# A change to a kernel

A Trainium2 kernel in raw Bass. Each change is traced through the code before it is run; then its result is given, and at the end why.

## The inputs

From the reference program:

~~~python
D_MODEL = 1024
BATCH = 1
SEQ = 128
DEPTH = 1
DEC_BATCH = 1
DEC_SEQ = 512
PAST_LEN = 128
GRID_W = 64
CONV_WIDTH = D_MODEL // 2
DN_HEADS = 4
DN_DK = (D_MODEL // 2) // DN_HEADS
DN_DV = (D_MODEL // 2) // DN_HEADS
DN_KEY = DN_HEADS * DN_DK
DN_VAL = DN_HEADS * DN_DV
CHUNK = 64
D_FF = 2816
N_MOD = 9
EPS = 1e-6
PROJ_DIM = 3 * CONV_WIDTH + 2 * DN_KEY + 2 * DN_VAL + 4 * DN_HEADS
SPLITS = [CONV_WIDTH, 2 * CONV_WIDTH, 3 * CONV_WIDTH,
          3 * CONV_WIDTH + 2 * DN_KEY + DN_VAL,
          3 * CONV_WIDTH + 2 * DN_KEY + 2 * DN_VAL]
kernel_name = "hybrid_conv_gdn_macaron_diffusion_step"
_drawn_inputs = setup_inputs
def setup_inputs(seed: int = 0) -> dict:
    key = jax.random.key(seed)
    ks = jax.random.split(key, 24)
    nrm = lambda k, shape, s: jax.random.normal(k, shape, jnp.float32) * s
    gain = lambda k, shape: 1.0 + 0.02 * jax.random.normal(k, shape, jnp.float32)
    dt = jnp.exp(jax.random.uniform(ks[15], (DEPTH, 2, DN_HEADS), jnp.float32,
                                    np.log(1e-3), np.log(1e-1)))
    return {
        "x_prompt": nrm(ks[0], (BATCH, SEQ, D_MODEL), 1.0),
        "x_sample": nrm(ks[1], (DEC_BATCH, DEC_SEQ, D_MODEL), 1.0),
        "state_dn_fwd": nrm(ks[2], (DEC_BATCH, DEPTH, DN_HEADS, DN_DK, DN_DV), 1.0),
        "state_dn_bwd": nrm(ks[3], (DEC_BATCH, DEPTH, DN_HEADS, DN_DK, DN_DV), 1.0),
        "c": nrm(ks[4], (DEC_BATCH, D_MODEL), 1.0),
        "c_ctx": nrm(ks[5], (D_MODEL,), 1.0),
        "w_ada": nrm(ks[6], (DEPTH, D_MODEL, N_MOD * D_MODEL), 0.5 * D_MODEL ** -0.5),
        "b_ada": nrm(ks[7], (DEPTH, N_MOD * D_MODEL), 0.02),
        "norm_ffn1": gain(ks[8], (DEPTH, D_MODEL)),
        "w_ffn1_in": nrm(ks[9], (DEPTH, D_MODEL, 2 * D_FF), D_MODEL ** -0.5),
        "w_ffn1_out": nrm(ks[10], (DEPTH, D_FF, D_MODEL), D_FF ** -0.5),
        "norm_mix": gain(ks[11], (DEPTH, D_MODEL)),
        "w_mix_in": nrm(ks[12], (DEPTH, D_MODEL, PROJ_DIM), D_MODEL ** -0.5),
        "conv_w": nrm(ks[13], (DEPTH, 3, CONV_WIDTH), 3 ** -0.5),
        "dn_conv_w": nrm(ks[14], (DEPTH, 3, 2 * DN_KEY + DN_VAL), 3 ** -0.5),
        "dn_a_log": jnp.log(jax.random.uniform(ks[16], (DEPTH, 2, DN_HEADS), jnp.float32, 1.0, 16.0)),
        "dn_dt_bias": dt + jnp.log(-jnp.expm1(-dt)),
        "dn_norm": gain(ks[17], (DEPTH, DN_DV)),
        "w_mix_out": nrm(ks[18], (DEPTH, CONV_WIDTH + DN_VAL, D_MODEL), (CONV_WIDTH + DN_VAL) ** -0.5),
        "norm_ffn2": gain(ks[19], (DEPTH, D_MODEL)),
        "w_ffn2_in": nrm(ks[20], (DEPTH, D_MODEL, 2 * D_FF), D_MODEL ** -0.5),
        "w_ffn2_out": nrm(ks[21], (DEPTH, D_FF, D_MODEL), D_FF ** -0.5),
        "norm_final": gain(ks[22], (D_MODEL,)),
    }
def setup_inputs(seed=0):
    import zlib
    import numpy as np
    out = dict(_drawn_inputs(seed))
    spreads = {}
    factors = {'state_dn_bwd': 2.887,
     'norm_ffn1': 8.0,
     'dn_norm': 64.0,
     'norm_ffn2': 21.738,
     'norm_final': 7.935}
    for name, (base, spread) in spreads.items():
        noise = np.random.default_rng([zlib.crc32(name.encode()), seed]).standard_normal(out[name].shape)
        drawn = base * np.exp(spread * noise) if base else spread * noise
        out[name] = __import__('jax').numpy.asarray(drawn.astype(out[name].dtype))
    for name, factor in factors.items():
        out[name] = (out[name] * factor).astype(out[name].dtype)
    return out
~~~

## The kernel

This version passes the check below. Parts that the changes do not touch are left out, as marked.

~~~python
from contextlib import ExitStack
import numpy as np
import concourse.bass as bass
from concourse import mybir
F32 = mybir.dt.float32
F32R = mybir.dt.float32r
BF16 = mybir.dt.bfloat16
ALU = mybir.AluOpType
ACT = mybir.ActivationFunctionType
P = 128
D = 1024
KD = D // P
# ... lines 13 to 24 left out
HEADS = 4
# ... lines 26 to 30 left out
BS = 16
# ... lines 32 to 34 left out
GROUPS_DN = 2 * NC
HPL = BPC * (BS * P + BS)
PREP0 = 11
# ... lines 38 to 43 left out
U_MI = U_F1O + 3 * KD
U_MO = U_MI + 28
# ... lines 46 to 51 left out
A_MI = A_F1O + KD
A_MO = A_MI + 28
# ... lines 54 to 62 left out
NCONST = C_ROW + 8
# ... lines 64 to 84 left out
def hybrid_layer(nc, x_prompt, x_sample, state_f, state_b, c, c_ctx, w_ada, b_ada, norm1, w1i, w1o, norm_mix,
# ... lines 86 to 88 left out
    with ctx:
        sem = lambda name: ctx.enter_context(nc.semaphore(name))
        place = {"at": 16512}
        def sb(name, shape, dt, at=None):
            size = int(np.prod(shape[1:])) * (2 if dt == BF16 else 4)
            if at is None:
                at = place["at"]
                place["at"] += (size + 31) // 32 * 32
            return nc.alloc_sbuf_tensor_at(name, shape, dt, offset=at)
        x = sb("x", [P, KD, T], F32)
        at_h = place["at"]
        h_hi = sb("h_hi", [P, KD, T + 2], F32R)
        h_lo = sb("h_lo", [P, KD, T + 2], F32R)
        at_g = place["at"]
# ... lines 103 to 119 left out
        ident = sb("ident", [P, P], F32)
# ... lines 121 to 139 left out
        B = 4 * T
# ... lines 141 to 160 left out
        Xm = sb("Xm", [P, HEADS, P], F32, at=at_g + 36 * B + 2048)
# ... lines 162 to 166 left out
        rows = sb("rows", [P, 8], F32, at=off)
# ... lines 168 to 173 left out
        spots = [at_g + 24 * B + 2048 * i for i in range(10)]
        per = lambda name: [sb(f"{name}{d}", [P, HEADS, P], F32, at=spots.pop(0)) for d in range(2)]
        DT = per("DT")
        Erow, LTp, QKp, qgp = per("Erow"), per("LTp"), per("QKp"), per("qgp")
        spots = [at_g + 20 * B + 2048 * i for i in range(2)]
        kep = per("kep")
        sub = {name: sb("sub_" + name, [P, BS, BS], F32, at=at_g + 32 * B + 1024 * i)
               for i, name in enumerate(("u", "n", "x", "xt", "tmp", "mask"))}
        x_of = (sub["x"], sub["x"], sb("sub_x2", [P, BS, BS], F32, at=at_ssq))
# ... lines 183 to 195 stand in the diff
        keep = lambda name, n: nc.dram_tensor(name, [NC, 2, n], F32).ap()
        d_lt = nc.dram_tensor("d_lt", [(NC + 1) // 2, 2 * HEADS * HPL], F32).ap()
        d_qk, d_qg, d_ke = keep("d_qk", P * CW), keep("d_qg", P * CW), keep("d_ke", P * CW)
        d_sel = nc.dram_tensor("d_sel", [(NC + 1) // 2, 2 * 4 * P * HEADS * BS], F32).ap()
# ... lines 200 to 204 left out
        w3_hi = sb("w3_hi", [P, KD * P], F32R, at=at_h + 6 * 4 * (T + 2) + 16)
        w3_lo = sb("w3_lo", [P, KD * P], F32R, at=at_h + 4 * (KD + 6) * (T + 2) + 16)
# ... lines 207 to 241 left out
        ps = [ctx.enter_context(nc.psum_tensor(f"ps{i}", [P, 512], F32)) for i in range(8)]
# ... lines 243 to 251 left out
        in_wab, in_tri, in_lev = in_x[0:3]
        WAB_IN, TRI_IN, LEV_IN, S_IN = 16 + 16, 16 + 80, 16 + 48, 16 + 16
# ... lines 254 to 256 left out
        hi_ready, lo_ready, mm_done = sem("hi_ready"), sem("lo_ready"), sem("mm_done")
# ... lines 258 to 282 left out
        cc_rdy, u_rdy, uc_rdy, y_rdy, z_rdy = (sem(n) for n in ("cc_rdy", "u_rdy", "uc_rdy", "y_rdy", "z_rdy"))
        wab_h, wab_rdy, ab_mm, ab_ev = (sem(n) for n in (
            "wab_h", "wab_rdy", "ab_mm", "ab_ev"))
        tok_tr, tok_evA, tok_evB = sem("tok_tr"), sem("tok_evA"), sem("tok_evB")
# ... lines 287 to 290 left out
        x_mm, xm_rdy, tr_mm, tt_mm, t_rdy, lev_rdy = (sem(n) for n in (
            "x_mm", "xm_rdy", "tr_mm", "tt_mm", "t_rdy", "lev_rdy"))
        t0_rdy, r0_rdy = (lambda n: (lev_rdy, 7 * n + 1)), (lambda n: (lev_rdy, 7 * n + 3))
        q_rdy, nt_rdy = (lambda n, i: (lev_rdy, 7 * n + 4 + i)), (lambda n, m: (lev_rdy, 7 * n + (2, 6, 7)[m]))
        re_rdy, rc_rdy, eq_rdy, e_rdy, wa_rdy, wc_rdy, ls_rdy = (sem(n) for n in (
# ... lines 296 to 303 left out
        xg_rdy, y_tr, y_ev, y_fin, out_done = (sem(n) for n in (
            "xg_rdy", "y_tr", "y_ev", "y_fin", "out_done"))
# ... lines 306 to 336 left out
        def _(sp):
# ... lines 338 to 385 left out
            def load_pair(f, s, q, cols):
                for b in range(2):
                    dst = raw_of(f, s, q)[:, b, :].rearrange("p (k f) -> p k f", k=KD)
# ... lines 389 to 418 left out
            def pack(b):
# ... lines 420 to 423 left out
                for d in range(2):
                    for odd in range(2):
                        p0 = 64 * d + m * odd
# ... lines 427 to 543 left out
            for t in range(NC):
                sp.wait_ge(*((y_fin, 1), (y_ev, KD + 1), (y_fin, 2), (y_ev, KD + 3), (y_fin, 3))[t])
                dst = y_prompt[0] if t == 0 else y_sample[0, (t - 1) * P:t * P, :]
# ... lines 547 to 549 left out
        def _(pe):
# ... lines 551 to 566 left out
            def acc_wait(a_half, slot):
                if not (isinstance(a_half, int) and a_half == 0):
                    pe.wait_ge(acc_free[slot], a_half)
# ... lines 570 to 635 left out
            def first_pair():
# ... lines 637 to 658 left out
                for s in range(2):
# ... lines 660 to 666 left out
                    last.then_inc(mm_done, 1)
            def swiglu_in(i, u0, a0, after=(lambda: None, lambda: None)):
                for b in range(2):
                    acc_wait(a0 // 2 + i, b)
# ... lines 671 to 676 left out
            for s in range(3):
                for half in range(2):
                    one, two = ada_steps(s, half)
# ... lines 680 to 695 left out
            def seven(f, s, q):
                X, Y, Z, W = xyzw[q]
# ... lines 698 to 700 left out
                if early:
                    acc_wait(A_OUT[f] // 2 - 2 + (1 if first else 2), 0)
# ... lines 703 to 709 left out
                if early:
                    acc_wait(A_OUT[f] // 2 - 2 + (1 if first else 2), 1)
# ... lines 712 to 744 left out
            def swiglu_out(u0, a0, g0, g_hi, g_lo, before=lambda j: None, after=lambda j: None, upto=KD):
                for j in range(upto):
                    s = j % 2
                    before(j)
                    acc_wait(a0 // 2 + j // 2, s)
# ... lines 750 to 754 left out
            hs = lambda t, h: t[:, h * P:h * P + P]
# ... lines 756 to 800 left out
            def tokens(t):
                if t == 0:
                    pe.wait_ge(qs_rdy, 12)
                    for d in range(2):
                        pe.wait_ge(dt_rdy[d], NC)
                for isv in range(2):
                    if t > 0:
                        pe.wait_ge((tok_evA, tok_evB)[isv], t)
                    for h in range(HEADS):
                        last = pe.transpose(ps[5 if isv else 4 if t < 2 else 1][:, h * P:h * P + P],
                                            qkv[:, (8 if isv else 4) + h, t * P:t * P + P], ident[:, :])
                    last.then_inc(tok_tr, 1)
            bank = [[ps[4 * d + i] for i in range(4)] for d in range(2)]
            x_bank, u_bank, t_bank = ps[3], ps[7], ps[0]
            def level_x(n, m):
                pe.wait_ge(*nt_rdy(n, m))
                if m == 0:
                    pe.wait_ge(*t0_rdy(n))
                else:
                    pe.wait_ge(t_rdy, 2 * n + m)
# ... lines 821 to 829 stand in the diff
            acc_wait(A_MI // 2, 1)
            unit(U_MI + 1, 1, KD, h_hi, h_lo, 1)
            spread(1)
            for n in range(2, 28):
                if n == 2:
                    unit(U_MI + n, 0, KD, h_hi, h_lo, 2)
                else:
                    acc_wait(A_MI // 2 + n // 2, n % 2)
# ... lines 838 to 844 stand in the diff
                        i = HEADS * t + n - 3
                        last = pe.matmul(ps[4][:, i:i + 1], ss[:, n - 3, t * P:t * P + P], ones[:, :], start=True, stop=True)
                    last.then_inc(ssm, 1)
                if n == 7:
                    pe.wait_ge(wab_rdy, 1)
                    pe.wait_ge(ss_rdy, 1)
                    for k in range(KD):
                        for i, m in enumerate((h_hi, h_lo)):
# ... lines 853 to 871 left out
                if 0 <= g + 1 < GROUPS_DN:
                    row(*divmod(g + 1, 2))
                if n == 25:
                    tokens(0)
                if n == 26:
                    tokens(1)
                    for d in range(2):
# ... lines 879 to 903 stand in the diff
                if n == 1:
                    pe.wait_ge(in_s[d], S_IN)
                for h in range(HEADS):
                    last = pe.matmul(hs(bank[d][1], h), ke[d][:, h, :], s_in[:, h, :], start=True, stop=True)
                last.then_inc(w_mm[d], 1)
            def v_product(n, d):
                pe.wait_ge(wa_rdy, 2 * n + d + 1)
                pe.wait_ge(wc_rdy, 2 * n + d + 1)
# ... lines 912 to 917 left out
            def s_product(n, d):
                pe.wait_ge(vn_rdy[d], n + 1)
                pe.wait_ge(kg_rdy[d], n + 1)
                for h in range(HEADS):
                    last = pe.matmul(hs(bank[d][1], h), kg[d][:, h, :], VN[d][:, h, :], start=True, stop=True)
                last.then_inc(s_mm[d], 1)
            def o_product(n, d, half):
                s_in = s_of(n, d)
                pe.wait_ge(vn_rdy[d], n + 1)
                pe.wait_ge(in_qk[d], 16 * (2 * n + 1))
                if n > 0:
                    pe.wait_ge(o_read[d], n - d)
                for h in range(2 * half, 2 * half + 2):
                    if n == 0:
                        last = pe.matmul(hs(bank[0][2], h), VN[d][:, h, :], QK[d][:, h, :], start=d == 0 and h == 0, stop=d == 1,
                                         skip_group_check=True)
                    else:
                        last = pe.matmul(hs(bank[d][2], h), VN[d][:, h, :], QK[d][:, h, :], start=True, stop=False)
                    if n > 0:
                        last = pe.matmul(hs(bank[d][2], h), s_in[:, h, :], qg[d][:, h, :], start=False, stop=True)
                if half == 1:
                    last.then_inc(o_mm[d], 1)
            def o_squares(i):
                pe.wait_ge(oq_rdy, HEADS + i + 1)
                if i == 0:
                    pe.wait_ge(wa_rdy, 2 * NC)
# ... lines 944 to 960 left out
            for n in range(-1, NC):
                nx, more = n + 1, n < NC - 1
# ... lines 963 to 968 left out
                if n == NC - 1:
                    o_squares(0)
                    for d in range(2):
# ... lines 972 to 990 stand in the diff
                        w_product(nx, 0, s_of(nx, 0))
                    else:
                        tokens(3)
                    turn_r(nx, 1)
                    if n >= 0:
                        w_product(nx, 1, s_of(nx, 1))
                    else:
                        tokens(4)
                    level_x(nx, 2)
# ... lines 1000 to 1006 left out
            def pair_tile(k, wait=None, units=(0, 1)):
# ... lines 1008 to 1010 left out
                for s in units:
# ... lines 1012 to 1016 left out
                    if k == KD - 1:
                        last.then_inc(mm_done, 1)
            def mix_out(j):
                s = 2 if j == 2 else j % 2
                pe.wait_ge(lo_ready, U_MO + j + 1)
# ... lines 1022 to 1028 left out
                last.then_inc(mm_done, 1)
            o_squares(2)
            pe.wait_ge(lo_ready, U_MO + 2)
# ... lines 1032 to 1046 left out
            for j in range(2, KD):
                if j > 2:
                    acc_wait(A_MO // 2 + j // 2, j % 2)
                mix_out(j)
            acc_wait(A_F2I // 2, 0)
            unit(U_F2I, 0, KD, h_hi, h_lo, 0, h_wait=lambda k: (h_rdy, 2 * KD + k + 1))
            sum_squares(2)
            acc_wait(A_F2I // 2, 1)
            unit(U_F2I + 1, 1, KD, h_hi, h_lo, 1, between=lambda k: spread(2) if k == 3 else None)
            unit(U_F2I + 2, 0, KD, h_hi, h_lo, 2)
            acc_wait(A_F2I // 2 + 1, 1)
# ... lines 1058 to 1071 left out
            def part(u, slot, to, t0, t1, k0, k1, start, stop):
# ... lines 1073 to 1078 left out
                last.then_inc(mm_done, 1)
# ... lines 1080 to 1085 left out
            acc_wait(A_F2O // 2 + 3, 1)
# ... lines 1087 to 1089 left out
            acc_wait(A_F2O // 2 + 4, 0)
# ... lines 1091 to 1101 left out
        def _(act):
            def split_hi(u, slot, kt, u_half, first=False):
                act.wait_ge(w_in[slot], 16 * u_half + 16)
                if not first:
                    act.wait_ge(mm_done, u - 1)
                nc.scalar.activation(w_hi[:, slot, 0:kt * P], w_raw[:, slot, 0:kt * P], ACT.Copy
                                     ).then_inc(hi_ready, 1)
            act.dma_start(ident[:, :], consts[:, C_ID:C_ID + P]).then_inc(in_id, 16)
# ... lines 1110 to 1124 left out
            nc.scalar.activation(vec[:, :], ps[0][:, 0:NROWS], ACT.Copy).then_inc(vec_rdy, 1)
            nc.scalar.activation(bada[:, :], ps[0][:, P:P + 9 * KD], ACT.Copy).then_inc(vec_rdy, 1)
            act.wait_ge(misc_set, 5)
            act.wait_ge(sq_rdy, NC)
            nc.scalar.activation(rms[:, :], rms[:, :], ACT.Sqrt, bias=eps[:, :], scale=1.0 / D).then_inc(rt_rdy, 1)
# ... lines 1130 to 1138 left out
            def ada_out(n, width):
# ... lines 1140 to 1142 left out
                nc.scalar.activation(ada_r[:, 0:width], adap[:, 0:width], ACT.Copy).then_inc(ada_row, 1)
# ... lines 1144 to 1147 left out
            def spread_out(m):
                act.wait_ge(sum_mm, 2 * m + 1)
                nc.scalar.activation(rinv[:, 0:4 * P], ps[4][:, :], ACT.Copy)
                nc.scalar.activation(rinv[:, 4 * P:T], ps[5][:, 0:P], ACT.Copy).then_inc(r_rdy, 1)
            def gained_hi(m, k):
                act.wait_ge(gain_rdy, 1 + k // 4 if m == 0 else 4)
                for i, t0, t1 in GROUPS:
                    last = nc.scalar.activation(h_hi[:, k, t0:t1], x[:, k, t0:t1], ACT.Identity,
                                                scale=gain[:, m, k, i:i + 1])
# ... lines 1157 to 1181 left out
            def normed(f, k):
                act.wait_ge(*n_rdy(f, k))
                for i, t0, t1 in GROUPS:
                    last = nc.scalar.activation(hf[:, k, t0:t1], xn[k % 2][:, t0:t1], ACT.Identity,
                                                scale=gain[:, 2 * f, k, i:i + 1], bias=mod[:, 6 * KD * f + k, i:i + 1])
                last.then_inc(vhi, 1)
            def part_hi(f, i, v, src):
                if i < 4:
                    act.wait_ge(*tsum(f, i))
                nc.scalar.activation(v[0][:, :, :], src, ACT.Copy).then_inc(vhi, 1)
# ... lines 1192 to 1204 left out
            def operand_hi(s, p, w, src):
                nc.scalar.activation(w[0][:, :], src, ACT.Copy).then_inc(oh_rdy, 1)
# ... lines 1207 to 1222 left out
            def seven(f, s, q, prep=True, before_c11=lambda: None):
                X, Y, Z, W = xyzw[q]
# ... lines 1225 to 1231 left out
                nc.scalar.activation(p1, X, ACT.Copy).then_inc(act_ev, 1)
                hi_last(f, s, q, ((mm_done, U_OUT[f]),) * 2 if first else ((pr_done, 7 * s - 1), (pr_done, 7 * s)))
                if first:
                    part_hi(f, 5, B21, hf[:, 4:KD, 0:TH])
                    part_hi(f, 6, B22, hf[:, 4:KD, TH:T])
                    for i in range(2):
                        act.wait_ge(*tl_rdy(f, 4))
                        nc.scalar.activation(B11[i][:, :, :], b11_g[i][:, :, :].bitcast(F32), ACT.Copy).then_inc(vhi, 1)
# ... lines 1240 to 1247 left out
            def halve_hi(f, k):
# ... lines 1249 to 1253 left out
                nc.scalar.activation(g2_hi[:, k, :], g32[:, k, :], ACT.Copy).then_inc(gh_rdy, 1)
# ... lines 1255 to 1312 left out
            flat = lambda t: t[:, :, :].rearrange("p h j -> p (h j)")
# ... lines 1314 to 1317 left out
            def tok(t):
                act.wait_ge(tok_tr, 2 * t + 1)
                if t == 0:
                    act.wait_ge(st_lt, 16 * NC)
                    for d in range(2):
                        act.wait_ge(st_qk[d], 16 * (3 * NC - 2))
                nc.scalar.activation(ktok[:, t, :], ps[4 if t < 2 else 1][:, :], ACT.Copy).then_inc(tok_evA, 1)
            def x_out(n, m):
# ... lines 1326 to 1332 stand in the diff
                return last
            for n in range(28):
                evicted = (acc_free[n % 2], A_MI // 2 + n // 2 + 1)
                if n == 4:
                    act.wait_ge(in_wab, WAB_IN)
                    nc.scalar.activation(wab_2[:, :, 0, :], wab[:, :, :], ACT.Copy).then_inc(wab_h, 1)
# ... lines 1339 to 1347 left out
                if n == PREP0:
                    act.wait_ge(dve_g, 2)
                    nc.scalar.activation(gsm["gl"][:, :, :, :], gsm["gt"][:, :, :, :], ACT.Exp)
                    nc.scalar.activation(gsm["kgs"][:, :, :, :], gsm["t2"][:, :, :, :], ACT.Exp).then_inc(act_g, 1)
                if n == 26:
                    tok(0)
# ... lines 1354 to 1359 stand in the diff
                    act.wait_ge(row_rdy[d], m + 1)
                    if m > 1:
                        act.wait_ge(qg_rdy[d], m - 1)
                    nc.scalar.activation(flat(Erow[d]), ps[4 + d][:, :], ACT.Exp).then_inc(erow_rdy[d], 1)
                g -= 1
                if 0 <= g < GROUPS_DN:
# ... lines 1366 to 1379 left out
                if n < CONV0:
# ... lines 1381 to 1384 left out
                    biased(cc, ACT.Identity).then_inc(pb_rdy, 1)
# ... lines 1386 to 1388 left out
                    nc.scalar.activation(cv[:, :], cc[:, :], ACT.Identity, scale=tap).then_inc(cv_rdy, 1)
# ... lines 1390 to 1394 left out
                elif n >= Z_0:
# ... lines 1396 to 1399 left out
                    nc.scalar.activation(zs[:, k, :], zs[:, k, :], ACT.Copy, scale=vec[:, R_DNN:R_DNN + 1]
                                         ).then_inc(z_rdy, 1)
                elif n % 3 == 0:
                    act.wait_ge(*evicted)
                    if n == CONV0:
                        act.wait_ge(uc_rdy, 12)
# ... lines 1406 to 1428 stand in the diff
                    "p (h j) -> p h j", h=HEADS), ACT.Copy).then_inc(o_read[d], 1)
            def first_state(d):
                act.wait_ge(s_mm[d], 1)
                nc.scalar.activation(flat(Sb[d]), ps[4 * d + 1][:, :], ACT.Copy).then_inc(s_rdy[d], 1)
# ... lines 1433 to 1437 left out
            act.wait_ge(in_lev, LEV_IN)
            for n in range(-1, NC):
                nx = n + 1
# ... lines 1441 to 1451 stand in the diff
                        tok(3)
                    if n > 0 and o_first(n, 0):
                        o_out(n, 0)
                    if n == 3:
                        split_hi(U_MO, 0, KD, U_MO // 2)
                    t_out(nx, 1)
                    if n < 0:
                        tok(4)
                    w_out(nx)
                    x_out(nx, 2)
# ... lines 1462 to 1472 left out
                if n in (1, 2):
                    act.wait_ge(y_rdy, 4)
                    for k in (2 * n - 2, 2 * n - 1):
                        nc.scalar.activation(yc_hi[:, k, :], yc[:, k, :], ACT.Copy).then_inc(yh_rdy, 1)
# ... lines 1477 to 1488 left out
            act.wait_ge(w_in[0], 16 * ((U_MO + 2) // 2) + 16)
            nc.scalar.activation(w3_hi[:, :], w_raw[:, 0, :], ACT.Copy).then_inc(hi_ready, 1)
# ... lines 1491 to 1524 left out
            def scale_x(j, t0=0, t1=T):
                if j > 1:
                    act.wait_ge(y_tr, j - 1)
                nc.scalar.activation(xg[:, j % 2, t0:t1], x[:, j, t0:t1], ACT.Identity,
                                     scale=vec[:, R_NF + j:R_NF + j + 1]).then_inc(xg_rdy, 1)
            def copy_y(j):
                act.wait_ge(y_tr, j + 1)
                nc.scalar.activation(yo[:, 0:4, j * P:j * P + P], ps[6][:, :].rearrange("p (t f) -> p t f", t=4), ACT.Copy)
                nc.scalar.activation(yo[:, 4, j * P:j * P + P], ps[7][:, 0:P], ACT.Copy).then_inc(y_ev, 1)
            def copy_last(i, t0, t1, bank):
                act.wait_ge(y_tr, KD + i)
                nc.scalar.activation(yo[:, t0:t1, P * (KD - 1):], bank[:, 0:(t1 - t0) * P].rearrange(
                    "p (t f) -> p t f", t=t1 - t0), ACT.Copy).then_inc(y_ev, 1)
# ... lines 1538 to 1541 left out
            def scale_row(i, t):
                act.wait_ge(r_rdy, 7 + i)
                act.wait_ge(y_ev, KD + 2 * i)
                nc.scalar.activation(yo[:, t, :], yo[:, t, :], ACT.Copy, scale=rfin[:, t:t + 1]).then_inc(y_ev, 1)
# ... lines 1546 to 1570 left out
        def _(dve):
# ... lines 1572 to 1662 left out
            def gate_first(f, i):
                dve.wait_ge(acc_free[1], A_IN[f] // 2 + i + 1)
                dve.wait_ge(sa_rdy, i + (SA0[f] + 1))
                dst = g32[:, i, :] if isinstance(i, int) else g32[:, bass.ds(i, 1), :].rearrange("p a t -> p (a t)")
# ... lines 1667 to 1701 left out
            def gate_pair(f, s):
# ... lines 1703 to 1706 left out
                dst = g32[:, i, :] if isinstance(i, int) else g32[:, bass.ds(i, 1), :].rearrange("p a t -> p (a t)")
                nc.vector.tensor_tensor(dst, sa[:, 0:T], pn[:, 0:T], ALU.mult).then_inc(gp_rdy, 1)
            def seven(f, s, q, prep=True, before_c21=lambda: None):
                X, Y, Z, W = xyzw[q]
# ... lines 1711 to 1832 left out
            def residual(m, j, done, a_slot, n):
                dve.wait_ge(mm_done, done)
# ... lines 1835 to 1874 left out
            def gates_first():
# ... lines 1876 to 1886 left out
                for d in range(2):
                    nc.vector.tensor_scalar(G["t3"][:, d], ab4[:, 2 * d + 1], -1.0, None, ALU.mult).then_inc(ab_ev, 1)
# ... lines 1889 to 1912 left out
            def prepare(i, d):
# ... lines 1914 to 1926 left out
                nc.vector.tensor_tensor(flat(QKp[d]), ps[7][:, :], flat(DT[d]), ALU.mult).then_inc(qk_rdy[d], 1)
                if d == 1 and i % 2 == 0:
                    for e in range(2):
                        dve.wait_ge(lt_rdy[e], i + 1)
                    if i == 0:
                        nc.vector.tensor_tensor(flat(LTp[1]), flat(LTp[1]), flat(LTp[0]), ALU.add).then_inc(ls_rdy, 1)
                    else:
                        for e in range(2):
                            nc.vector.tensor_tensor(flat(LTp[e]), flat(LTp[e]), flat(LTp[3 - e]), ALU.add).then_inc(ls_rdy, 1)
            def sub_start(b):
# ... lines 1937 to 1945 left out
                nc.vector.tensor_tensor(neg[half:P, :, :], u[half:P, :, :].rearrange("p a b -> p b a"),
                                        mask[half:P, :, :], ALU.mult).then_inc(u_read, 1)
                link(nc.vector.tensor_scalar(xs[:, :, :], mask[:, :, :], 0.0, None, ALU.max))
            def sub_rows(j1, j0, b=0):
                neg, xs, tmp = sub["n"], x_of[b], sub["tmp"]
                for j in range(j1, j0 - 1, -1):
                    w = BS - 1 - j
                    link(nc.vector.tensor_tensor(
                        tmp[:, 0:w, 0:w], neg[:, j:j + 1, j + 1:BS].to_broadcast([P, w, w]),
                        xs[:, j + 1:BS, j + 1:BS].rearrange("p k i -> p i k"), ALU.mult))
                    link(nc.vector.tensor_reduce(xs[:, j, j + 1:BS], tmp[:, 0:w, 0:w], mybir.AxisListType.X, ALU.add))
# ... lines 1957 to 1961 left out
            def tok(t):
                dve.wait_ge(tok_tr, 2 * t + 2)
                if t == 0:
                    dve.wait_ge(st_lt, 16 * NC)
                    for d in range(2):
# ... lines 1967 to 1972 stand in the diff
                    nc.vector.tensor_tensor(wab_2[:, :, 1, :], wab[:, :, :], wab_2[:, :, 0, :].bitcast(F32), ALU.subtract
                                            ).then_inc(wab_rdy, 1)
                if n == 6:
                    dve.wait_ge(in_tri, TRI_IN)
                    nc.vector.tensor_copy(negb[:, :, :], negf[:, :, :])
                    link(nc.vector.tensor_copy(identb[:, :], ident[:, :]))
                if n == 9:
                    gates_first()
                if 0 <= n - PREP0 - 2 < GROUPS_DN:
                    prepare(*divmod(n - PREP0 - 2, 2))
# ... lines 1983 to 1993 left out
                if 9 <= n <= PREP0:
                    for t in range(2 * (n - 9), min(2 * (n - 9) + 2, NC)):
                        kt = qkv[:, 4:8, t * P:t * P + P]
                        dve.wait_ge(k_mm, t + 1)
                        nc.vector.tensor_tensor(kt, kt, ps[4 + t % 2][:, :].rearrange("p (h j) -> p h j", h=HEADS), ALU.mult
                                                ).then_inc(qn_rdy, 1)
                if n == 26:
                    tok(0)
                    sub_rows(3, 0)
                    sub_end()
# ... lines 2004 to 2010 stand in the diff
                elif n <= 12:
                    dve.wait_ge(pb_rdy, n)
                elif n > Z_0:
                    dve.wait_ge(z_rdy, 2 * (n - Z_0 - 1) + 1)
                elif n % 3 == 0:
                    dve.wait_ge(y_rdy, (n - CONV0) // 3)
                elif n % 3 == 1:
# ... lines 2018 to 2043 left out
                elif n % 3 == 2:
                    m = (n - CONV0) // 3
                    dve.wait_ge(acc_free[n % 2], A_MI // 2 + n // 2 + 1)
                    shifted(yc[:, m, :], cv).then_inc(y_rdy, 1)
# ... lines 2048 to 2060 left out
                if n == 24:
                    sub_start(1)
                    sub_rows(BS - 2, 9)
                if n == 25:
                    sub_rows(8, 4)
# ... lines 2066 to 2068 left out
            def o_add(i):
                c0 = ODONE[i]
                dve.wait_ge(osq_rdy, i + 1)
                if i == 0:
# ... lines 2073 to 2093 stand in the diff
                for d in range(2):
# ... lines 2095 to 2101 stand in the diff
                if n == 0:
                    dve.wait_ge(act_g, 5)
                beta4 = G["beta"][:, d, chunk(n, d), :].rearrange("p (h a) -> p h a", a=1).to_broadcast([P, HEADS, P])
                nc.vector.tensor_tensor(VN[d][:, :, :], b3(bank[d][1]), beta4, ALU.mult).then_inc(vn_rdy[d], 1)
# ... lines 2106 to 2120 left out
            def o_out(n, d):
                c0 = chunk(n, d)
                dve.wait_ge(o_mm[d], n + 1)
                dst = ot[:, :, c0 * P:c0 * P + P]
                dve.wait_ge(o_read[1 - d], NC - c0 if d == 0 else c0 + 1)
                nc.vector.tensor_tensor(dst, dst, b3(bank[d][2]), ALU.add).then_inc(o_read[d], 1)
            dve.wait_ge(in_lev, LEV_IN)
            for n in range(-1, NC):
                nx, more = n + 1, n < NC - 1
                if n >= 0:
                    for d in range(2):
                        new_v(n, d)
                if n == NC - 1:
# ... lines 2134 to 2144 stand in the diff
                    update(nx, 1)
                    if n == 3:
                        split_lo(U_MO, 0, KD)
                    if n < 0:
                        tok(3)
                        sub_rows(6, 6, 2)
                    else:
                        for d in range(2):
                            v_less(nx, d)
# ... lines 2154 to 2179 left out
            def o_scale(i):
# ... lines 2181 to 2185 left out
                nc.vector.tensor_tensor(oc, oc, b3(ps[4 + i % 3]), ALU.mult).then_inc(on_rdy, 1)
# ... lines 2187 to 2195 left out
            dve.wait_ge(hi_ready, U_MO + 3)
# ... lines 2197 to 2244 left out
            def residual_part(bank, pieces, done):
                dve.wait_ge(mm_done, done)
# ... lines 2247 to 2254 left out
            def scale_row(i, t):
                dve.wait_ge(r_rdy, 7 + i)
                dve.wait_ge(y_ev, KD + 2 * i)
                nc.vector.tensor_scalar(yo[:, t, :], yo[:, t, :], rfin[:, t:t + 1], None, ALU.mult).then_inc(y_fin, 1)
# ... lines 2259 to 2274 left out
        def _(pool):
# ... lines 2276 to 2289 left out
            pool.wait_ge(in_lev, LEV_IN)
# ... lines 2291 to 2295 left out
            def mask(n, m):
# ... lines 2297 to 2301 left out
                nc.gpsimd.tensor_tensor(NT[i % 2][:, :, :], LT[:, :, :], rep(lev[:, m, :]), ALU.mult).then_inc(lev_rdy, 1)
            def keys(n):
                if n == 0:
# ... lines 2305 to 2307 left out
                    pool.wait_ge(y_rdy, 4)
# ... lines 2309 to 2314 left out
            for n in range(NC):
# ... lines 2316 to 2320 left out
                expand(Tc0, n, 0).then_inc(lev_rdy, 1)
                mask(n, 0)
                if n > 0:
# ... lines 2324 to 2331 stand in the diff
                expand(Re[0], n, 2).then_inc(lev_rdy, 1)
                if n > 0:
                    pool.wait_ge(tr_mm, 3 * n - 1)
                    pool.wait_ge(e_rdy, 2 * n)
                expand(Rc[0], n, 3).then_inc(lev_rdy, 1)
# ... lines 2337 to 2346 left out
            for i in range(EARLY):
                oc = ot[:, :, ODONE[i] * P:ODONE[i] * P + P]
                pool.wait_ge(osq_rdy, i + 1)
                nc.gpsimd.tensor_tensor(oc, oc, zs[:, :, ODONE[i] * P:ODONE[i] * P + P], ALU.mult).then_inc(oz_rdy, 1)
# ... lines 2351 to 2354 left out
def kernel(**inputs):
# ... lines 2356 to 2359 left out
    for name in _INS:
        a = np.ascontiguousarray(inputs[name])
        arrays[f"in_{name}"] = a
        args.append(nc.dram_tensor(f"in_{name}", a.shape, mybir.dt.from_np(a.dtype), kind="ExternalInput").ap())
    arrays["in_consts"] = constants()
    args.append(nc.dram_tensor("in_consts", (P, NCONST), F32, kind="ExternalInput").ap())
    for i, shape in enumerate(_OUTS):
        args.append(nc.dram_tensor(f"out_{i}", shape, F32, kind="ExternalOutput").ap())
# ... lines 2368 to 2370 left out
~~~

## The check

Each version is built for the chip and then run in the instruction-level simulator with its race detector on. The run must end, and the outputs must be finite and agree with the reference within bounds. A version can fail by a data race, a semaphore race, a deadlock, NaN or inf, wrong values, a read of memory that it has not written, or a refusal by the build. The simulator fills memory that was never written with NaN and refuses most reads of bytes that still belong to an earlier tile.

## Change 1, to the kernel above

~~~diff
--- before.py
+++ after.py
@@ -183,13 +183,19 @@
         early = [at_g + 32 * B + 6144, at_g + 32 * B + 8192, at_g + 36 * B + 6144, at_g + 36 * B + 8192]
         Tc0, NTa, LT, Rc0 = (sb(n, [P, HEADS, P], F32, at=at) for n, at in zip(("Tc0", "NTa", "LT", "Rc0"), early))
         LTp += [sb(f"LTk{d}", [P, HEADS, P], F32, at=early[d]) for d in range(2)]
-        spots = [at_h + 2048 * i for i in range(20)] + [at_g + 40 * B + 2048 * i for i in range(5)] + \
-                [at_g + 8 * B + 2048 * i for i in range(5)]
+        spots = [at_g + 40 * B + 2048 * i for i in range(4)] + [at_h + 2048 * i for i in range(18)] + \
+                [at_g + 8 * B + 2048, at_g + 8 * B + 4096, at_g + 40 * B + 8192, at_g + 8 * B]
         one = lambda name: sb(name, [P, HEADS, P], F32, at=spots.pop(0))
         NT = [NTa, one("NTb")]
         Tm = one("Tm")
-        Re = [one("Re1"), one("Re2")]
-        Rc = [one("Rc1"), one("Rc2")]
+        Re, Rc = [one("Re1")], [one("Rc1")]
+        Re.append(one("Re2"))
+        Rc.append(one("Rc2"))
+        Re20, Rc20 = (sb(f"R{i}20", [P, HEADS, P], F32, at=at_g + 22 * B + 2048 * i) for i in range(2))
+        def re_of(n, m):
+            return Re20 if n == 0 and m == 1 else Re[m]
+        def rc_of(n, m):
+            return Rc20 if n == 0 and m == 1 else Rc[m]
         W = per("W")
         QK, qg, ke = (per(n) for n in ("QK", "qg", "ke"))
         kg, VN, VD, Sa, Sb, Sc = (per(n) for n in ("kg", "VN", "VD", "Sa", "Sb", "Sc"))
@@ -821,9 +827,33 @@
                 if n > 0 or m > 0:
                     pe.wait_ge(xm_rdy, 3 * n + m)
                 for h in range(HEADS):
-                    last = pe.matmul(hs(ps[6] if n == 0 and m == 0 else x_bank, h), NT[(3 * n + m) % 2][:, h, :], (Tm if m else Tc0)[:, h, :],
+                    last = pe.matmul(hs(ps[6] if n == 0 and m < 2 else x_bank, h), NT[(3 * n + m) % 2][:, h, :], (Tm if m else Tc0)[:, h, :],
                                      start=True, stop=True)
                 last.then_inc(x_mm, 1)
+            def level_tr(n, m):
+                pe.wait_ge(xm_rdy, 3 * n + m + 1)
+                if m == 0:
+                    pe.wait_ge(*r0_rdy(n))
+                    if n > 0:
+                        pe.wait_ge(wa_rdy, 2 * n)
+                else:
+                    pe.wait_ge(rc_rdy, 2 * n + m)
+                for h in range(HEADS):
+                    last = pe.matmul(hs(u_bank, h), Xm[:, h, :], (rc_of(n, m - 1) if m else Rc0)[:, h, :], start=True, stop=True)
+                last.then_inc(tr_mm, 1)
+            def turn_r(n, m):
+                pe.wait_ge(re_rdy, 2 * n + m + 1)
+                if n > 0 or m > 0:
+                    pe.wait_ge(t_rdy, 2 * n + m)
+                for h in range(HEADS):
+                    last = pe.transpose(hs(t_bank, h), re_of(n, m)[:, h, :], ident[:, :])
+                last.then_inc(tt_mm, 1)
+            def first_levels(k):
+                if k == 2:
+                    level_tr(0, 0)
+                if k == 5:
+                    acc_wait(A_MO // 2, 0)
+                    turn_r(0, 0)
             acc_wait(A_MI // 2, 0)
             unit(U_MI, 0, KD, h_hi, h_lo, 0, h_wait=lambda k: (h_rdy, KD + k + 1))
             sum_squares(1)
@@ -838,7 +868,8 @@
                     unit(U_MI + n, n % 2, KD, h_hi, h_lo, n % 2,
                          between=(lambda k: gate_sums() if k == 1 else None) if n == PREP0 else
                          (lambda k: products((n - PREP0 - 2) // 2) if k == 1 else None)
-                         if n in range(PREP0 + 4, PREP0 + 2 + GROUPS_DN, 2) else lambda k: None)
+                         if n in range(PREP0 + 4, PREP0 + 2 + GROUPS_DN, 2) else
+                         first_levels if n == 27 else lambda k: None)
                 if 3 <= n <= 6:
                     pe.wait_ge(q2_rdy, n - 2)
                     for t in range(NC):
@@ -879,25 +910,7 @@
                         pe.wait_ge(lt_rdy[d], NC)
                         pe.wait_ge(qk_rdy[d], NC)
                     level_x(0, 0)
-            acc_wait(A_MO // 2, 0)
-            def level_tr(n, m):
-                pe.wait_ge(xm_rdy, 3 * n + m + 1)
-                if m == 0:
-                    pe.wait_ge(*r0_rdy(n))
-                    if n > 0:
-                        pe.wait_ge(wa_rdy, 2 * n)
-                else:
-                    pe.wait_ge(rc_rdy, 2 * n + m)
-                for h in range(HEADS):
-                    last = pe.matmul(hs(u_bank, h), Xm[:, h, :], (Rc0, Rc[0], Rc[1])[m][:, h, :], start=True, stop=True)
-                last.then_inc(tr_mm, 1)
-            def turn_r(n, m):
-                pe.wait_ge(re_rdy, 2 * n + m + 1)
-                if n > 0 or m > 0:
-                    pe.wait_ge(t_rdy, 2 * n + m)
-                for h in range(HEADS):
-                    last = pe.transpose(hs(t_bank, h), Re[m][:, h, :], ident[:, :])
-                last.then_inc(tt_mm, 1)
+            level_x(0, 1)
             def w_product(n, d, s_in):
                 pe.wait_ge(in_ke[d], 16 * n)
                 pe.wait_ge(s_rdy[d], n)
@@ -972,19 +985,17 @@
                         for half in range(2):
                             o_product(n, d, half)
                     o_squares(1)
+                if n < 0:
+                    tokens(2)
+                    acc_wait(A_MO // 2, 1)
+                elif more:
+                    level_tr(nx, 0)
+                    s_product(n, 0)
+                    turn_r(nx, 0)
+                    s_product(n, 1)
+                    level_x(nx, 1)
+                    o_product(n, 0, 0)
                 if more:
-                    level_tr(nx, 0)
-                    if n >= 0:
-                        s_product(n, 0)
-                    turn_r(nx, 0)
-                    if n >= 0:
-                        s_product(n, 1)
-                    else:
-                        tokens(2)
-                        acc_wait(A_MO // 2, 1)
-                    level_x(nx, 1)
-                    if n >= 0:
-                        o_product(n, 0, 0)
                     level_tr(nx, 1)
                     if n >= 0:
                         o_product(n, 0, 1)
@@ -1326,7 +1337,17 @@
                 act.wait_ge(x_mm, 3 * n + m + 1)
                 if n > 0 or m > 0:
                     act.wait_ge(tr_mm, 3 * n + m)
-                nc.scalar.activation(flat(Xm), ps[6 if n == 0 and m == 0 else 3][:, :], ACT.Copy).then_inc(xm_rdy, 1)
+                nc.scalar.activation(flat(Xm), ps[6 if n == 0 and m < 2 else 3][:, :], ACT.Copy).then_inc(xm_rdy, 1)
+            def t_out(n, m):
+                act.wait_ge(tt_mm, 2 * n + m + 1)
+                nc.scalar.activation(flat(Tm), ps[0][:, :], ACT.Copy).then_inc(t_rdy, 1)
+            def rows_on(n):
+                act.wait_ge(re_rdy, 2 * n + 1)
+                if n > 0:
+                    act.wait_ge(wa_rdy, 2 * n)
+                    act.wait_ge(tr_mm, 3 * n)
+                for i, dst in ((2, re_of(n, 1)), (3, rc_of(n, 1))):
+                    nc.scalar.activation(flat(dst), flat(Re[0]), ACT.Identity, scale=rows[:, i:i + 1]).then_inc(eq_rdy, 1)
             def biased(dst, func):
                 for g, t0, t1 in GROUPS:
                     last = nc.scalar.activation(dst[:, t0:t1], pn[:, t0:t1], func, bias=pn[:, T + g:T + g + 1])
@@ -1354,6 +1375,11 @@
                 if n == 27:
                     tok(1)
                     x_out(0, 0)
+                    t_out(0, 0)
+                    act.wait_ge(y_rdy, 4)
+                    rows_on(0)
+                    x_out(0, 1)
+                    tok(2)
                 g = n - PREP0 - 1
                 if 2 <= g < GROUPS_DN:
                     m, d = divmod(g, 2)
@@ -1406,23 +1432,13 @@
                     else:
                         act.wait_ge(u_rdy, (n - CONV0) // 3)
                     biased(cc, ACT.Identity).then_inc(cc_rdy, 1)
-            def t_out(n, m):
-                act.wait_ge(tt_mm, 2 * n + m + 1)
-                nc.scalar.activation(flat(Tm), ps[0][:, :], ACT.Copy).then_inc(t_rdy, 1)
-            def rows_on(n):
-                act.wait_ge(re_rdy, 2 * n + 1)
-                if n > 0:
-                    act.wait_ge(wa_rdy, 2 * n)
-                    act.wait_ge(tr_mm, 3 * n)
-                for i, dst in ((2, Re[1]), (3, Rc[1])):
-                    nc.scalar.activation(flat(dst), flat(Re[0]), ACT.Identity, scale=rows[:, i:i + 1]).then_inc(eq_rdy, 1)
             def w_out(n):
                 act.wait_ge(rc_rdy, 2 * n + 2)
                 for d in range(2):
                     p0 = 64 * (1 - d)
                     if n > 0:
                         act.wait_ge(v_mm[d], n)
-                    nc.scalar.activation(flat(W[d])[p0:p0 + 64], flat(Rc[1])[p0:p0 + 64], ACT.Copy).then_inc(wc_rdy, 1)
+                    nc.scalar.activation(flat(W[d])[p0:p0 + 64], flat(rc_of(n, 1))[p0:p0 + 64], ACT.Copy).then_inc(wc_rdy, 1)
             def o_out(n, d):
                 act.wait_ge(o_mm[1 if n == 0 else d], n + 1)
                 nc.scalar.activation(ot[:, :, chunk(n, d) * P:chunk(n, d) * P + P], ps[4 * d + 2][:, :].rearrange(
@@ -1441,11 +1457,10 @@
                 if n < NC - 1:
                     if n == 0:
                         first_state(0)
-                    t_out(nx, 0)
-                    rows_on(nx)
-                    if n < 0:
-                        tok(2)
-                    x_out(nx, 1)
+                    if n >= 0:
+                        t_out(nx, 0)
+                        rows_on(nx)
+                        x_out(nx, 1)
                     if n == 0:
                         first_state(1)
                     if n < 0:
@@ -1967,6 +1982,21 @@
                         dve.wait_ge(st_qk[d], 16 * (3 * NC - 2))
                 nc.vector.tensor_copy(vtok[:, t, :], ps[5][:, :]).then_inc(tok_evB, 1)
             flat = lambda t: t[:, :, :].rearrange("p h j -> p (h j)")
+            def update(n, m):
+                dve.wait_ge(tr_mm, 3 * n + m + 1)
+                for i, (dst, rdy) in enumerate(((re_of(n, m), re_rdy), (rc_of(n, m), rc_rdy))):
+                    if m == 0:
+                        dve.wait_ge(*q_rdy(n, i))
+                    else:
+                        dve.wait_ge(e_rdy, 2 * n + i + 1)
+                    nc.vector.scalar_tensor_tensor(out=flat(dst), in0=ps[7][:, :], scalar=rows[:, 2 * m + i:2 * m + i + 1],
+                                                   in1=flat(dst), op0=ALU.mult, op1=ALU.add).then_inc(rdy, 1)
+            def rows_add(n):
+                dve.wait_ge(rc_rdy, 2 * n + 1)
+                for i, dst in enumerate((re_of(n, 1), rc_of(n, 1))):
+                    dve.wait_ge(eq_rdy, 2 * n + i + 1)
+                    nc.vector.scalar_tensor_tensor(out=flat(dst), in0=flat(Rc[0]), scalar=rows[:, 3 - i:4 - i],
+                                                   in1=flat(dst), op0=ALU.mult, op1=ALU.add).then_inc(e_rdy, 1)
             for n in range(28):
                 if n == 4:
                     dve.wait_ge(wab_h, 1)
@@ -2004,7 +2034,11 @@
                 if n == 27:
                     tok(1)
                     sub_start(2)
-                    sub_rows(BS - 2, 8, 2)
+                    sub_rows(BS - 2, 11, 2)
+                    dve.wait_ge(in_lev, LEV_IN)
+                    update(0, 0)
+                    sub_rows(10, 8, 2)
+                    rows_add(0)
                 dve.wait_ge(mm_done, U_MI + n + 1)
                 if n == 0:
                     dve.wait_ge(r_rdy, 4)
@@ -2073,21 +2107,6 @@
                     dve.wait_ge(oq_rdy, HEADS)
                 nc.vector.tensor_tensor(osq[i % 3][:, :, :], osq[i % 3][:, :, :], qkv[:, 0:4, c0 * P:c0 * P + P], ALU.add
                                         ).then_inc(oq_rdy, 1)
-            def update(n, m):
-                dve.wait_ge(tr_mm, 3 * n + m + 1)
-                for i, (dst, rdy) in enumerate(((Re[m], re_rdy), (Rc[m], rc_rdy))):
-                    if m == 0:
-                        dve.wait_ge(*q_rdy(n, i))
-                    else:
-                        dve.wait_ge(e_rdy, 2 * n + i + 1)
-                    nc.vector.scalar_tensor_tensor(out=flat(dst), in0=ps[7][:, :], scalar=rows[:, 2 * m + i:2 * m + i + 1],
-                                                   in1=flat(dst), op0=ALU.mult, op1=ALU.add).then_inc(rdy, 1)
-            def rows_add(n):
-                dve.wait_ge(rc_rdy, 2 * n + 1)
-                for i, dst in enumerate((Re[1], Rc[1])):
-                    dve.wait_ge(eq_rdy, 2 * n + i + 1)
-                    nc.vector.scalar_tensor_tensor(out=flat(dst), in0=flat(Rc[0]), scalar=rows[:, 3 - i:4 - i],
-                                                   in1=flat(dst), op0=ALU.mult, op1=ALU.add).then_inc(e_rdy, 1)
             def w_add(n):
                 dve.wait_ge(tr_mm, 3 * n + 3)
                 dve.wait_ge(re_rdy, 2 * n + 2)
@@ -2095,7 +2114,7 @@
                     p0 = 64 * d
                     if n > 0:
                         dve.wait_ge(v_mm[d], n)
-                    nc.vector.tensor_tensor(flat(W[d])[p0:p0 + 64], flat(Re[1])[p0:p0 + 64], ps[7][p0:p0 + 64, :], ALU.add
+                    nc.vector.tensor_tensor(flat(W[d])[p0:p0 + 64], flat(re_of(n, 1))[p0:p0 + 64], ps[7][p0:p0 + 64, :], ALU.add
                                             ).then_inc(wa_rdy, 1)
             def new_v(n, d):
                 dve.wait_ge(v_mm[d], n + 1)
@@ -2134,11 +2153,13 @@
                     o_add(1)
                     split_lo(U_MO + 1, 1, KD)
                 if more:
-                    update(nx, 0)
+                    if n >= 0:
+                        update(nx, 0)
                     if n > 0:
                         for d in range(2):
                             new_state(n, d)
-                    rows_add(nx)
+                    if n >= 0:
+                        rows_add(nx)
                     if n < 0:
                         tok(2)
                         sub_rows(7, 7, 2)
@@ -2324,8 +2345,7 @@
                     pool.wait_ge(tr_mm, 3 * n - 2)
                 expand(Rc0, n, 1).then_inc(lev_rdy, 1)
                 if n == 0:
-                    pool.wait_ge(mm_done, U_MO)
-                    pool.wait_ge(tok_tr, 1)
+                    pool.wait_ge(y_rdy, 4)
                 if n > 0:
                     pool.wait_ge(tt_mm, 2 * n - 1)
                     pool.wait_ge(eq_rdy, 2 * n)
~~~

### Trace

1. The hunks, in order.
   - Layout: `spots` is reordered. `Re`/`Rc` take new addresses, and `Re20`/`Rc20` are added at `at_g + 22 * B`.
   - PE: `level_x` uses ps[6] for n=0, m<2. `level_tr` and `turn_r` move up, and `first_levels` runs (0,0) inside unit 27. `level_x(0, 1)` follows, and the n=-1 trip keeps `tokens(2)` and the slot 1 wait.
   - ACT: `t_out(0,0)`, `rows_on(0)`, `x_out(0,1)` and `tok(2)` move into trip 27.
   - DVE: `update(0,0)` and `rows_add(0)` move into trip 27, with `sub_rows(14,8)` cut in two.
   - Pool: the waits on mm_done and tok_tr become `pool.wait_ge(y_rdy, 4)`.

2. Do the spots suffice? The list holds 4 + 18 + 4 = 26. The pops are NTb, Tm, Re1, Rc1, Re2, Rc2 (6), W (2), QK/qg/ke (6), and kg/VN/VD/Sa/Sb/Sc (12): 26 in all. NTb, Tm, Re1 and Rc1 land at 40B + 0, 2048, 4096, 6144. Re2 and Rc2 take at_h + 0 and 2048, W slots 2-3, QK 4-5, qg 6-7, ke 8-9, kg 10-11, VN 12-13, VD 14-15, Sa 16-17. Sb sits at 8B + 2048 and 8B + 4096, and Sc at 40B + 8192 and 8B. Sc had those same two addresses before. The list fits exactly.

3. Does Re20 overlap kep or DT? T = 640, so B = 2560. kep covers 51200 to 55296 from at_g, Re20/Rc20 cover 56320 to 60416, and DT begins at 24B = 61440. Nothing printed overlaps. The earlier owner of 22B is in left-out lines. The first write is ACT's in `rows_on(0)`, behind `act.wait_ge(y_rdy, 4)` and `act.wait_ge(re_rdy, 1)`.

4. Are all uses of the renamed pair moved? `level_tr` takes `rc_of(n, m - 1)`, `turn_r` takes `re_of(n, m)`, `w_out` takes `rc_of(n, 1)`, and `w_add` takes `re_of(n, 1)`. `update` and `rows_add` follow. For n=0, `rows_on` writes Re20/Rc20, `rows_add` adds, `update(0,1)` adds, then the readers come. For n=1 everything returns to Re2/Rc2. The names are consistent.

5. Does trip 27 deadlock?
   - PE after unit 26 runs `tokens(1)` and `level_x(0,0)`, so x_mm = 1.
   - ACT `x_out(0,0)` brings xm_rdy to 1. PE at k=2 waits xm_rdy 1 and lev_rdy 3, then tr_mm = 1.
   - DVE `update(0,0)` waits tr_mm 1, lev_rdy 4 and 5. Pool gives those after y_rdy 4, which the n=23 conv unit completes. re_rdy and rc_rdy become 1.
   - PE at k=5 waits acc_free[0] at A_MO//2 = A_MI//2 + 14, unit 26's eviction in the previous trip, and re_rdy 1. tt_mm = 1.
   - ACT `t_out(0,0)` gives t_rdy 1; `rows_on(0)` gives eq_rdy 2; DVE `rows_add(0)` gives e_rdy 2, and DVE goes on to mm_done of unit 27.
   - PE finishes unit 27; `level_x(0,1)` waits lev_rdy 6, t_rdy 1, xm_rdy 1; ACT `x_out(0,1)` gives xm_rdy 2; `tokens(2)` then serves `tok(2)`.
   
   The chain has no cycle, provided the splits of unit 27 come before these blocks; those calls are in left-out lines. For DVE the split must precede its own mm_done wait, which directly follows the block.

6. Are the PSUM banks free? ps[7] was last read by `prepare`, and PE waited qk_rdy NC before `level_x(0,0)`. Unit 27 runs in slot 1, while turn_r writes ps[0] behind the slot 0 wait. tokens(2) writes ps[1] after that same wait. ps[6] is rewritten by `level_x(0,1)` only after xm_rdy 1, so ACT's read has ended. ps[3] is first used by `level_x(0,2)`, after `acc_wait(A_MO // 2, 1)`. `level_tr(0,1)` rewrites ps[7] after rc_rdy 1, the second and last DVE read. The Trainium skill's PSUM page makes two engines on one bank and quadrant an error, and these waits separate them. The open accumulation of unit 27 is in other banks, so `start=True` on ps[7] clears no bit of it.

7. ACT reads `rows` in `rows_on(0)` ahead of its own `act.wait_ge(in_lev, LEV_IN)`. Is the load ordered? re_rdy 1 comes from `update(0,0)`, and DVE waits in_lev immediately before that update. The order passes through re_rdy.

8. Does Tm at 40B + 2048 get written by `t_out(0,0)` before ACT's y_rdy wait? tt_mm 1 follows re_rdy 1, which follows DVE's conv work and Pool's y_rdy wait. Ordered. NTb is written by mask(0,1), after the Pool wait in lev_rdy order. Re1/Rc1 are written directly after it.

9. What did the removed Pool wait protect? `mm_done, U_MO` kept Pool off at_h, the bytes of h_hi and h_lo that unit 27 reads. Re1, Rc1 and NTb have left that area. kg, at at_h + 20480 to 24576, is still there, and Pool's `keys(0)` apparently writes it. Its head shows `pool.wait_ge(y_rdy, 4)` with three lines left out. A wait there on tokens after unit 27, or on mm_done, would order it; a wait on only the first token would not. The deciding lines are left out. The same holds for SP's loads of QK, qg and ke, which were in at_h before and carry waits of their own out of sight.

10. Do other at_h tenants come late enough? W, VN, Re2/Rc2 and Sa are written in the level loop, after PE products that follow unit 27; the skill's TensorE page has matmuls completing in program order. Sb is written by `first_state` after s_mm 1, in the 8B block that already held Sc[1].

11. At the tail, w3_hi covers at_h + 15424 to 19520, now qg[1] and ke instead of W[1] and QK. `w_product` and `o_product` read those no later than QK was read. w3_lo from 35968 meets Sa[1] where it met VN[1] and VD; Sa[1], if it is the last s_in, is read in the same `o_product` calls as VN[1].

12. `sub_rows(14,11)` then `(10,8)` covers rows 14 to 8 once, and 7 and 6 follow later.

13. Every printed dependency closes. The riskiest access is Pool's kg write after the lost mm_done wait, whose guard is out of sight; the riskiest visible one is `turn_r(0,0)` into ps[0] during unit 27, closed by `acc_wait(A_MO // 2, 0)`. The forecast is a pass, with a data race as the main alternative.

Verdict before the run: it passes the check (chance of passing: 66 in 100).

### Result

The version passed the check. It also gave the right result on a Trainium2 chip.

## Why change 1 passed

A near version failed with a data race:

~~~text
RaceCondition: Single-core race (core 0)
WRITE(w3_lo_166) without proper synchronization with prior op READ(Sb0_161) that updates out_done to 16, but this WRITE only waited on out_done >= 0. The prior op is SDMA packets on HWDGE queue of Activation (qActDynamicHW) engines 0,1,2,3,4,5,6,7,8,9,10,11,12,13,14,15 (#11 on engine 0).
Prior Instruction I-9659 : ACT DMACopy wait:S[s_rdy0]>=1 out=[dt.float32@out_2_set:[[128, 128], [16384, 4], [1, 128]]] in=[dt.float32@Sb0_161_set:[[512, 128], [128, 4], [1, 128]]] queue=qActDynamicHW mode=Copy oob_is_err=True cce_op=AluOpType.bypass single_packet=False ant_dge_precooked=True  update:S[out_done]+=16
[cut]
~~~

From that version to this one:

~~~diff
--- before.py
+++ after.py
@@ -184,6 +184,6 @@
         Tc0, NTa, LT, Rc0 = (sb(n, [P, HEADS, P], F32, at=at) for n, at in zip(("Tc0", "NTa", "LT", "Rc0"), early))
         LTp += [sb(f"LTk{d}", [P, HEADS, P], F32, at=early[d]) for d in range(2)]
-        spots = [at_g + 40 * B + 2048 * i for i in range(4)] + [at_h + 2048 * i for i in range(20)] + \
-                [at_g + 40 * B + 8192] + [at_g + 8 * B + 2048 * i for i in range(5)]
+        spots = [at_g + 40 * B + 2048 * i for i in range(4)] + [at_h + 2048 * i for i in range(18)] + \
+                [at_g + 8 * B + 2048, at_g + 8 * B + 4096, at_g + 40 * B + 8192, at_g + 8 * B]
         one = lambda name: sb(name, [P, HEADS, P], F32, at=spots.pop(0))
         NT = [NTa, one("NTb")]
~~~

The layout could break in bytes that are reused while a DMA may still be storing the state out. The message gives the rule, and the DMA skill page agrees: a DMA's source is free once its completion semaphore has been waited on.

`w3_lo` starts at at_h + 4 * 14 * 642 + 16 = at_h + 35968 and is 4096 bytes long, so it ends at at_h + 40064. The near version listed 20 spots at `at_h`. After 18 pops there, Sa[1] ends at 36864, Sb[0] takes 36864 to 38912 and Sb[1] takes 38912 to 40960. Sb[0] lies wholly under `w3_lo`, and Sb[1] does up to 40064.

The DMA in I-9659 reads Sb0 into out_2 after `s_rdy0` reaches 1 and adds 16 to `out_done`. The write of `w3_lo` waited only for `out_done` >= 0. The writing instruction is cut from the message; it is likely the low-half split before the third mix-out unit.

This version stops at `range(18)` and puts Sb at `at_g + 8 * B + 2048, at_g + 8 * B + 4096`. Only Sa[1], 34816 to 36864, still meets `w3_lo`. The kernel before the change kept Sb at at_g + 40 * B + 4096 and + 6144, also clear of it. No wait changed between the two versions.

The trace in hindsight. The forecast was right. Steps 10 and 11 decided it: Sb in the 8B block, and w3_lo meeting only Sa[1]. Neither named the DMA that reads Sb0, so the real risk was closed by addresses alone.

Step 11 is false in "no later than QK was read": in `o_product`, for n > 0, the `qg` matmul follows the `QK` matmul of the same head.

Step 10's "that already held Sc[1]" is weak support: Sc[1] fills 8B to 8B + 2048, and Sb begins at 8B + 2048, where no earlier popped tile lay.

Step 9 rested on left-out lines for kg and the SP loads, step 3 for 22B's earlier owner, step 5 for the splits, and step 11 on a guess about Sa[1]. The pass settles these doubts for the simulator's check.

To carry over. When a list of addresses is reordered, compute each tile's byte range against every later tenant, such as a weight buffer. For a tile that a DMA stores out, look for a wait on that DMA's completion before the bytes are written again.
